# A change to a kernel

A Trainium2 kernel in raw Bass. Each change is traced through the code before it is run; then its result is given, and at the end why.

## The inputs

From the reference program:

~~~python
D_MODEL = 1024
BATCH = 1
SEQ = 1024
DEPTH = 1
N_MIXERS = 2
EPS = 1e-6
ATT_Q_HEADS = 16
ATT_KV_HEADS = 4
ATT_GROUP = ATT_Q_HEADS // ATT_KV_HEADS
ATT_HEAD_DIM = 64
WINDOW = 128
ATT_BLOCK = 128
REL_BUCKETS = 32
REL_MAX_DIST = 128
RET_HEADS = 4
RET_QK_DIM = D_MODEL // RET_HEADS
RET_V_DIM = 2 * RET_QK_DIM
RET_CHUNK = 128
ROPE_BASE = 10000.0
FFN_HIDDEN = -(-8 * D_MODEL // (3 * 256)) * 256
CHUNK = 64
N_MOD = 6
M_HEADS = 4
M_QK_DIM = 128
M_V_DIM = 256
M_QK_WIDTH = M_HEADS * M_QK_DIM
M_V_WIDTH = M_HEADS * M_V_DIM
CONV_WIDTH = 4
A_HEADS = 8
Q_LORA = 384
KV_LORA = 256
QK_NOPE = 128
QK_ROPE = 64
V_HEAD = 128
A_V_WIDTH = A_HEADS * V_HEAD
ROPE_THETA = 10000.0
Q_BLOCK = 128
N_BRANCHES = 2
IN_SIZES = (M_QK_WIDTH, M_QK_WIDTH, M_V_WIDTH, M_V_WIDTH, M_HEADS, M_HEADS,
            Q_LORA, KV_LORA, QK_ROPE, N_BRANCHES * D_MODEL)
D_IN = sum(IN_SIZES)
IN_SPLIT_POINTS = tuple(sum(IN_SIZES[:i + 1]) for i in range(len(IN_SIZES) - 1))
N_GROUPS = 4
def setup_inputs(seed=0):
    out = dict(first_inputs(seed))
    for name, value in second_inputs(seed + 1).items():
        if name != "x":
            out[name + "_2"] = value
    return out
def setup_inputs(seed=0):
    import zlib
    import numpy as np
    out = dict(_drawn_inputs(seed))
    spreads = {}
    factors = {'att_sink': 64.0,
     'mix_norm_pre': 3.931,
     'mix_norm_post': 2.864,
     'ffn_norm_pre': 2.675,
     'ffn_norm_post': 3.423,
     'mod_b_2': 3.458,
     'norm1_g_2': 8.0,
     'conv_b_2': 8.0,
     'igate_b_2': 64.0,
     'fgate_b_2': 7.545,
     'q_norm_g_2': 8.0,
     'kv_norm_g_2': 8.0,
     'w_uq_2': 3.751,
     'norm2_g_2': 5.39,
     'b_group_2': 7.762,
     'b_router_2': 8.0,
     'final_norm_g_2': 7.517}
    for name, (base, spread) in spreads.items():
        noise = np.random.default_rng([zlib.crc32(name.encode()), seed]).standard_normal(out[name].shape)
        drawn = base * np.exp(spread * noise) if base else spread * noise
        out[name] = __import__('jax').numpy.asarray(drawn.astype(out[name].dtype))
    for name, factor in factors.items():
        out[name] = (out[name] * factor).astype(out[name].dtype)
    return out
~~~

## The kernel

This version passes the check below. Parts that the changes do not touch are left out, as marked.

~~~python
from contextlib import ExitStack
import numpy as np
import concourse.bass as bass
from concourse import mybir
F32 = mybir.dt.float32
F32R = mybir.dt.float32r
I32 = mybir.dt.int32
U32 = mybir.dt.uint32
ACT = mybir.ActivationFunctionType
ALU = mybir.AluOpType
AX = mybir.AxisListType
P = 128
D = 1024
KD = D // P
S = 1024
NB = S // P
HALF = 512
# ... lines 18 to 20 left out
KIB = 1024
BASE = 16512
X_AT = BASE
A_AT = X_AT + 32 * KIB
B_AT = A_AT + 64 * KIB
W_AT = B_AT + 64 * KIB
C_AT = W_AT + 24 * KIB
FREE_AT = C_AT + 4 * KIB
# ... lines 29 to 33 left out
        self.psum = ctx.enter_context(nc.psum_tensor("psum", [P, 8, HALF], F32))
        at = C_AT
# ... lines 36 to 43 left out
    def place(self, name, shape, dt, at):
        return self.nc.alloc_sbuf_tensor_at(name, shape, dt, offset=at)
# ... lines 46 to 54 left out
        at = W_AT if raw_at else W_AT + 8 * kw
# ... lines 56 to 61 left out
    def __init__(self, chip, name, w_dram, cond_at, mod_at, places, cols=384, slots=1):
        self.chip, self.w_dram, self.cond_at, self.mod_at, self.COLS, self.slots = chip, w_dram, cond_at, mod_at, cols, slots
# ... lines 64 to 70 left out
        self.summed, self.turned = (chip.sem(f"{name}_{x}") for x in ("summed", "turned"))
# ... lines 72 to 126 left out
        at = self.mod_at
# ... lines 128 to 140 left out
def norm_modulate(chip, name, xs, n_k, n, load_x=None, update=None, gain=None, scale_col=None, shift_col=None,
# ... lines 142 to 171 left out
    with nc.Block() as block:
# ... lines 173 to 202 left out
        def _(act):
# ... lines 204 to 218 left out
            for k in range(n_k):
                if k % 2 == 0:
                    act.wait_ge(q["t"], k + 1)
                    free_ring(act, k)
                    if scale_col is not None:
                        nc.scalar.activation(full(k), tt[k % 4][:], ACT.Identity, scale=coef[:, k:k + 1],
                                             bias=chip.mod[:, shift_col + k:shift_col + k + 1]).then_inc(q["full_a"], 1)
                    else:
                        nc.scalar.activation(full(k), tt[k % 4][:], ACT.Identity, scale=coef[:, k:k + 1]).then_inc(q["full_a"], 1)
                if whole is None:
                    full_made(act, k)
                    nc.scalar.copy(hi[:, k, :], full(k)).then_inc(q["hi"], 1)
# ... lines 231 to 282 left out
def gemm(chip, name, w_dram, n_m, n_k, hi, lo, n, banks_read, on_act=None, on_dve=None, on_pool=None,
# ... lines 284 to 308 left out
    with nc.Block() as block:
# ... lines 310 to 327 left out
        def _(act):
            def split(slot, s, arrived):
                act.wait_ge(w_in[slot], arrived)
                act.wait_ge(used, s + 1)
                nc.scalar.copy(w_hi[:, slot, :], w_raw[:, slot, :]).then_inc(hi_made, 1)
# ... lines 333 to 415 left out
def project(chip, name, w_dram, n_k, hi, lo, n, y, acc, post_gain, gate_col, chunks=1, raw_at=None, load_x=None, beside=None, halves=None):
# ... lines 417 to 443 left out
    def on_act(act, j, u, sums, used, done):
# ... lines 445 to 447 left out
        if gate_col is None:
            nc.scalar.copy(tile_of(y, 2 * j + u), sums).then_inc(copied, 1)
# ... lines 450 to 511 left out
AH, AG, DH = 16, 4, 64
HPG = AH // AG
BAND = 3 * P
BIG = -8.0e30
def token_major(chip, pe, a_hi, a_lo, w_hi, w_lo, n_k, width, before, summed, bank=0):
# ... lines 517 to 525 left out
class BandWeights:
# ... lines 527 to 538 left out
    def split_hi(self, act, g, m):
        act.wait_ge(self.w_in[m % 2], (32 * g + 16 + 8 * m) if m != 1 else (16 * g + 16))
        self.nc.scalar.copy(self.hi[:, m, :], self.raw[:, m % 2, :]).then_inc(self.hi_made, 1)
# ... lines 542 to 545 left out
def opening(chip, A, h_hi, h_lo, v, bias, bias_table_dram, weights):
# ... lines 547 to 549 left out
    SH, SC = 0, KD
# ... lines 551 to 566 left out
    turned = chip.place("bias_turned", [P, AH, BAND], F32, B_AT + 32 * KIB)
# ... lines 568 to 576 left out
    with nc.Block() as block:
        @block.sync
        def _(sp):
# ... lines 580 to 602 left out
            src = bass.AP(tensor=bias_table_dram.tensor, offset=0, ap=[[1, P], [HALF, AH], [1, BAND]])
            sp.dma_start(turned[:], src).then_inc(q["spread"], 16)
            weights.load(sp, 0, 2)
        @block.gpsimd
        def _(pool):
            nc.gpsimd.memset(chip.ones[:], 1.0).then_inc(q["made"], 1)
            nc.gpsimd.memset(chip.eps[:], EPS).then_inc(q["made"], 1)
            nc.gpsimd.memset(chip.ident[:], 0.0).then_inc(q["zeroed"], 1)
            pool.wait_ge(q["zeroed"], 1)
# ... lines 612 to 660 left out
        def _(act):
# ... lines 662 to 670 left out
            nc.scalar.activation(rstd[:], chip.psum[:, 0:2, :].rearrange("p h t -> p (h t)"), ACT.Sqrt, scale=1.0 / D,
                                 bias=chip.eps[:, 0:1]).then_inc(q["root"], 1)
            act.wait_ge(q["sc_rows"], 1)
            nc.scalar.copy(sc_row[:], chip.psum[0:1, 2:4, :].rearrange("p h t -> p (h t)")).then_inc(q["sc_row"], 1)
            act.wait_ge(q["wv_in"], 16)
            nc.scalar.copy(v_hi[:], v_raw[:]).then_inc(q["v_hi"], 1)
            act.wait_ge(q["coef"], 1)
            for k in range(KD):
                if k % 2 == 0:
# ... lines 680 to 682 left out
                    nc.scalar.activation(full[k % 2][:], x[:, k, :], ACT.Identity, scale=coef[:, k:k + 1],
                                         bias=chip.mod[:, SH + k:SH + k + 1]).then_inc(q["full_a"], 1)
                full_made(act, k)
                nc.scalar.copy(h_hi[:, k, :], full[k % 2][:]).then_inc(q["hi"], 1)
# ... lines 687 to 692 left out
        def _(dve):
# ... lines 694 to 734 left out
                        dve.wait_ge(q["lo"], k - 1)
                        dve.wait_ge(q["hi"], k - 1)
                    v_.tensor_scalar(full[k % 2][:], x[:, k, :], coef[:, k:k + 1], chip.mod[:, SH + k:SH + k + 1],
                                     ALU.mult, ALU.add).then_inc(q["full_d"], 1)
                if k >= 1:
                    dve.wait_ge(q["hi"], k)
                    v_.tensor_tensor(h_lo[:, k - 1, :], full[(k - 1) % 2][:], h_hi[:, k - 1, :].bitcast(F32), ALU.subtract)\
                        .then_inc(q["lo"], 1)
            dve.wait_ge(q["spread"], 16)
            v_.tensor_copy(bias[:], turned[:, :, ::-1]).then_inc(q["bias"], 1)
# ... lines 745 to 767 stand in the diff
        body(AG - 1, False)
    def band(n):
        lo, hi = max(0, n - 1), min(NB, n + 2)
        return lo, hi - lo, (lo - (n - 1)) * P
    with nc.Block() as block:
        @block.sync
        def _(sp):
            sp.dma_start(sinks[:], sink_dram.broadcast_to([P, AH])).then_inc(sink_in, 16)
            with sp.Fori(1, AG) as g:
                for m in range(3):
                    weights.load(sp, g, m)
        @block.gpsimd
        def _(pool):
            def body(g, more):
                pool.wait_ge(logits, NU * g + 2)
                nc.gpsimd.tensor_copy(bias_g[:], bias[:, ds(HPG * g, HPG), :]).then_inc(staged, 1)
                pool.wait_ge(probs, NU * g + 1)
                pool.wait_ge(pv_done, NU * g + 1)
                nc.gpsimd.tensor_copy(vg[:], v[:, :, ds(DH * g, DH)]).then_inc(staged, 1)
                nc.gpsimd.tensor_copy(lg[:, :, 0], sinks[:, ds(HPG * g, HPG)]).then_inc(staged, 1)
                if more:
                    for m in range(3):
                        weights.split_lo(pool, g + 1, m)
            pool.wait_ge(sink_in, 16)
            groups(pool, body)
        @block.scalar
        def _(act):
            act.sem_inc(pt_made, 2)
            act.sem_inc(y_written, 2)
            act.sem_inc(probs, 1)
            def split_hi(g, m):
# ... lines 799 to 821 stand in the diff
            groups(act, body)
        @block.vector
# ... lines 824 to 843 stand in the diff
                        dve.wait_ge(scored, NU * g + u + 1)
                        nc.vector.memset(nm, 0.0).then_inc(cleared, 1)
                        nc.vector.tensor_tensor_reduce(out=lg[:, i, 1:1 + nk * P], in0=chip.psum[:, 4 + u % 2, 0:nk * P],
                                                       in1=bias_g[:, i, j0:j0 + nk * P], scale=DH ** -0.5,
                                                       scalar=lg[:, i, 0:1], op0=ALU.add, op1=ALU.max,
                                                       accum_out=mx).then_inc(logits, 1)
# ... lines 850 to 857 stand in the diff
                        if i == 0:
                            dve.wait_ge(o_turned, NB * g + n + 1)
                        dve.wait_ge(rden_made, NU * g + w + 1)
                        nc.vector.tensor_scalar(o_tm[:, n % 2, i * DH:(i + 1) * DH], chip.psum[:, w % 2, 0:DH],
                                                stats[:, RD, w % 8:w % 8 + 1], None, ALU.mult).then_inc(scaled, 1)
            groups(dve, body)
        @block.tensor
        def _(pe):
            def project_tile(g, m):
                pe.wait_ge(lo_made, 3 * g + m + 2)
                for k in range(KD):
                    for p3, (w, a) in enumerate(((w_hi, h_hi), (w_hi, h_lo), (w_lo, h_hi))):
                        for h in range(2):
                            mm = nc.tensor.matmul(chip.psum[:, BANKS[m] + h, :], w[:, m, k * P:(k + 1) * P],
                                                  a[:, k, h * HALF:(h + 1) * HALF],
# ... lines 873 to 896 stand in the diff
                        for c in range(nk):
# ... lines 898 to 915 stand in the diff
                            mm = nc.tensor.transpose(chip.psum[:, 2 + n % 2, c * P:(c + 1) * P],
                                                     o_tm[:, n % 2, c * P:(c + 1) * P], chip.ident[:])
# ... lines 918 to 924 stand in the diff
    def __init__(self, chip, name, y, hi, lo, n_k, slot=0):
        self.nc, self.y, self.hi, self.lo, self.n_k, self.slot = chip.nc, y, hi, lo, n_k, slot
        self.hi_made, self.lo_made = chip.sem(name + "_hi_made"), chip.sem(name + "_lo_made")
    def on_act(self, act):
        for k in range(self.n_k):
            self.nc.scalar.copy(self.hi[:, k, :], self.y[:, k, :]).then_inc(self.hi_made, 1)
    def on_dve(self, dve):
        for k in range(self.n_k):
            dve.wait_ge(self.hi_made, k + 1)
            self.nc.vector.tensor_tensor(self.lo[:, k, :], self.y[:, k, :], self.hi[:, k, :].bitcast(F32),
# ... lines 935 to 941 left out
def latents(chip, w_dram, h_hi, h_lo, lat):
    nc = chip.nc
    copied = chip.sem("lat_copied")
    def on_act(act, j, u, sums, used, done):
        act.wait_ge(used, done)
        nc.scalar.copy(tile_of(lat, 2 * j + u), sums).then_inc(copied, 1)
    gemm(chip, "lat", w_dram, N_LAT, KD, h_hi, h_lo, S, lambda pe, j, u: pe.wait_ge(copied, 2 * j + u + 1),
         on_act=on_act, start={"act": lambda act: act.sem_inc(copied, 2)})
def rotary_key(chip, rope_dram, fold_dram, lat1, table, key):
    nc = chip.nc
    fold = chip.place("rk_fold", [P, P], F32, W_AT + 8 * KIB)
    turned = chip.place("rk_turned", [P, S], F32, W_AT + 12 * KIB)
# ... lines 954 to 957 left out
    def on_dve(dve):
        dve.wait_ge(loaded, 32)
        nc.vector.tensor_tensor(turned[:], lat1, table[:], ALU.mult).then_inc(made, 1)
        dve.wait_ge(folded, 1)
        nc.vector.tensor_copy(key[:], chip.psum[:, 4:6, :].rearrange("p h t -> p (h t)"))
    def on_pe(pe):
        pe.wait_ge(made, 1)
        for h in range(2):
            mm = nc.tensor.matmul(chip.psum[:, 4 + h, :], fold[:], turned[:, h * HALF:(h + 1) * HALF], start=True, stop=True)
        mm.then_inc(folded, 1)
    return on_sp, on_pe, on_dve
def latent_attention(chip, w_dram, cq, ckv, table, key, y):
# ... lines 970 to 978 left out
    pr = chip.place("la_pr", [P, 2, S], F32, FREE_AT)
    pt = chip.place("la_pt", [P, 2, S], F32, FREE_AT + 8 * KIB)
    o_tm = chip.place("la_o", [P, 2, P], F32, FREE_AT + 16 * KIB)
    stats = chip.place("la_stats", [P, 5, 4], F32, FREE_AT + 17 * KIB)
    names = ("w_in", "hi_made", "lo_made", "projected", "ready", "v_summed", "v_ready", "scored", "masked", "maxed", "negmax",
             "probs", "turned", "pt_a", "pt_b", "pv_done", "rden_made", "scaled", "o_turned", "y_written")
    (w_in, hi_made, lo_made, projected, ready, v_summed, v_ready, scored, masked, maxed, negmax, probs, turned, pt_a, pt_b,
     pv_done, rden_made, scaled, o_turned, y_written) = (chip.sem("la_" + s) for s in names)
    MX, NM, RS, RD = range(4)
# ... lines 988 to 994 left out
    with nc.Block() as block:
# ... lines 996 to 1007 left out
        def _(act):
            act.sem_inc(pt_a, 2)
            act.sem_inc(y_written, 2)
            def split_hi(h):
                act.wait_ge(w_in, 16 * h + 16)
                nc.scalar.copy(w_hi[:], raw[:]).then_inc(hi_made, 1)
            def body(h, more):
                act.wait_ge(projected, 3 * h + 1)
                nc.scalar.copy(q[:], two(0)).then_inc(ready, 1)
                act.wait_ge(projected, 3 * h + 3)
                nc.scalar.copy(k[:], two(0)).then_inc(ready, 1)
                for n in range(NB):
                    act.wait_ge(v_summed, NB * h + n + 1)
                    nc.scalar.copy(v[:, n, :], chip.psum[:, 6 + n % 2, 0:P]).then_inc(v_ready, 1)
                for u in range(NB + 4):
                    if more and u == 3:
                        split_hi(h + 1)
                    if u < NB:
                        w = (u + 1) * P
                        act.wait_ge(negmax, NB * h + u + 1)
                        nc.scalar.activation(pr[:, u % 2, 0:w], two(2 * (u % 2))[:, 0:w], ACT.Exp, scale=MLA_SCALE,
                                             bias=stats[:, NM, u % 4:u % 4 + 1],
                                             accum_out=stats[:, RS, u % 4:u % 4 + 1]).then_inc(probs, 1)
                    t = u - 1
                    if 0 <= t < NB:
                        w = min(HALF, (t + 1) * P)
                        act.wait_ge(turned, NB * h + t + 1)
                        nc.scalar.copy(pt[:, t % 2, 0:w], chip.psum[:, 4, 0:w]).then_inc(pt_a, 1)
# ... lines 1036 to 1040 left out
            act.sem_inc(probs, 1)
# ... lines 1042 to 1044 left out
        def _(dve):
            dve.sem_inc(scaled, 2)
            dve.sem_inc(pt_b, 1)
            with dve.Fori(0, MH) as h:
                dve.wait_ge(projected, 3 * h + 2)
                nc.vector.tensor_tensor(qr[:], two(2), table[:], ALU.mult).then_inc(ready, 1)
                for u in range(NB + 3):
                    b = u - 3
                    if b >= 0:
                        dve.wait_ge(pv_done, NB * h + b + 1)
                        nc.vector.reciprocal(stats[:, RD, b % 4:b % 4 + 1], stats[:, RS, b % 4:b % 4 + 1]).then_inc(rden_made, 1)
                        dve.wait_ge(o_turned, NB * h + b + 1)
                        dve.wait_ge(rden_made, NB * h + b + 1)
                        nc.vector.tensor_scalar(o_tm[:, b % 2, :], chip.psum[:, 6, (b % 2) * P:(b % 2 + 1) * P],
                                                stats[:, RD, b % 4:b % 4 + 1], None, ALU.mult).then_inc(scaled, 1)
                    if u < NB:
# ... lines 1061 to 1063 left out
                        dve.wait_ge(scored, NB * h + u + 1)
# ... lines 1065 to 1068 left out
                        nc.vector.tensor_scalar(st[NM], st[MX], -MLA_SCALE, None, ALU.mult).then_inc(negmax, 1)
                    t = u - 1
                    if DEEP <= t < NB:
                        w = (t + 1) * P - HALF
                        dve.wait_ge(turned, NB * h + t + 1)
                        nc.vector.tensor_copy(pt[:, t % 2, HALF:HALF + w], chip.psum[:, 5, 0:w]).then_inc(pt_b, 1)
        @block.tensor
        def _(pe):
            pe.sem_inc(o_turned, 2)
            with pe.Fori(0, MH) as h:
                pe.wait_ge(lo_made, h + 2)
                pe.wait_ge(probs, NB * h + 1)
                for m, (w0, n_k, (a_hi, a_lo)) in enumerate(((WQ, Q_K, cq), (WR, Q_K, cq), (WK, KV_K, ckv))):
# ... lines 1082 to 1089 left out
                    mm.then_inc(projected, 1)
                pe.wait_ge(scaled, NB * h + 2)
# ... lines 1092 to 1095 left out
                for u in range(NB + 4):
                    if u < NB:
                        if u >= 2:
                            pe.wait_ge(probs, NB * h + u)
# ... lines 1100 to 1104 left out
                        mm.then_inc(scored, 1)
                    t = u - 1
                    if 0 <= t < NB:
                        pe.wait_ge(probs, NB * h + t + 2)
# ... lines 1109 to 1114 left out
                        mm.then_inc(turned, 1)
                    b = u - 2
                    if 0 <= b < NB:
# ... lines 1118 to 1122 left out
                        pe.wait_ge(scaled, NB * h + b + 2)
# ... lines 1124 to 1128 left out
                    if b >= 0:
                        pe.wait_ge(scaled, NB * h + b + 3)
# ... lines 1131 to 1134 left out
class GateRows:
    ONE, LI, F, T, B, G, M = range(7)
    def __init__(self, chip, gates, bias_dram, rows_dram, g_cols):
        self.chip, self.gates, self.bias_dram, self.rows_dram, self.g_cols = chip, gates, bias_dram, rows_dram, g_cols
        self.r = chip.place("gr_rows", [XH, 7, S], F32, X_AT + 4 * KIB)
        self.bias = chip.place("gr_bias", [XH, 2], F32, FREE_AT + 16 * KIB)
# ... lines 1141 to 1143 left out
    def start_sp(self, sp):
        sp.dma_start(self.bias[:], self.bias_dram).then_inc(self.loaded, 16)
    def start_dve(self, dve):
        dve.memset(self.r[:, self.ONE, :], 1.0).then_inc(self.step, 1)
    def on_act(self, act, j, u):
        nc, r, step = self.chip.nc, self.r, self.step
        LI, F, T, G, M = self.LI, self.F, self.T, self.G, self.M
        if (j, u) == (1, 1):
            act.wait_ge(self.loaded, 16)
            nc.scalar.activation(r[:, LI, :], self.gates[0:XH, :], ACT.Identity, bias=self.bias[:, 0:1]).then_inc(step, 1)
            nc.scalar.activation(r[:, F, :], self.gates[32:32 + XH, :], ACT.Identity, bias=self.bias[:, 1:2]).then_inc(step, 1)
# ... lines 1155 to 1157 left out
            nc.scalar.activation(r[:, T, :], r[:, T, :], ACT.Exp, scale=-1.0).then_inc(step, 1)
# ... lines 1159 to 1161 left out
        elif (j, u) == (6, 1):
            act.wait_ge(step, 13)
            nc.scalar.activation(r[:, T, :], r[:, T, :], ACT.Exp, scale=-1.0).then_inc(step, 1)
# ... lines 1165 to 1197 left out
def mlstm(chip, w_dram, wv_dram, conv_dram, rows_dram, g_cols, h_hi, h_lo, y):
# ... lines 1199 to 1228 left out
    UNITS = [(c, j) for c in range(2) for j in range(4 * c + 4)]
    NU = len(UNITS)
# ... lines 1231 to 1241 left out
    with nc.Block() as block:
# ... lines 1243 to 1256 left out
        def _(pool):
# ... lines 1258 to 1273 left out
            def body(h, more):
                pool.wait_ge(s_["y_made"], 4 * h + 1)
                nc.gpsimd.tensor_copy(g_h[:], tile_of(g_cols, h)).then_inc(s_["staged"], 1)
                for i in range(2):
                    nc.gpsimd.tensor_copy(conv[:, i, :], tile_of(conv_all, XH * i + h)).then_inc(s_["staged"], 1)
# ... lines 1279 to 1293 left out
        def _(act):
            def split_tile(h, m, first=False):
                act.wait_ge(w_in[m % 2], 32 * h + 16 + 16 * (m // 2))
                if not first:
                    act.wait_ge(s_["projected"], NT * h + m - 1)
                nc.scalar.copy(w_hi[:, m % 2, :], raw[:, m % 2, :]).then_inc(s_["hi_made"], 1)
            def split_v(h):
                act.wait_ge(s_["vw_in"], 16 * h + 16)
                nc.scalar.copy(v_hi[:], v_raw[:]).then_inc(s_["v_hi_made"], 1)
            def body(h, more):
                for i in range(2):
                    act.wait_ge(s_["projected"], NT * h + i + 1)
                    act.wait_ge(s_["padded"], 2 * h + 2)
                    nc.scalar.copy(pre[:, i, TAPS:TAPS + S], two(2 * i)).then_inc(s_["pre_made"], 1)
                split_tile(h, 2)
                split_tile(h, 3)
                for n in range(NB):
# ... lines 1311 to 1314 left out
                    nc.scalar.copy(v[:, n, :], chip.psum[:, 4 + n % 2, 0:VW]).then_inc(s_["v_ready"], 1)
                for i in range(2):
                    act.wait_ge(s_["projected"], NT * h + 3 + i)
# ... lines 1318 to 1320 left out
                for u, (c, j) in enumerate(UNITS):
# ... lines 1322 to 1326 left out
                    if u >= 2:
                        act.wait_ge(s_["weighted"], NU * h + u)
                    own = P if DIAG[u] else 0
                    at = c * HALF + t0
                    if own:
                        nc.scalar.activation(ew[:, u % 2, 0:P], m_cut[:, at:at + P], ACT.Exp, scale=-1.0,
                                             bias=g_h[:, j:j + 1]).then_inc(s_["decay"], 1)
                    if w > own:
                        nc.scalar.activation(ew[:, u % 2, own:w], m_row[:, at + own:at + w], ACT.Exp, scale=-1.0,
                                             bias=g_h[:, j:j + 1]).then_inc(s_["decay"], 1)
# ... lines 1337 to 1341 left out
        def _(dve):
            def sums_of(i, c):
                return chip.psum[:, 2 + 3 * c + i, :]
            def floor_den(h, c):
                dve.wait_ge(s_["applied"], NU * h + (4, NU)[c])
# ... lines 1347 to 1372 left out
            with dve.Fori(0, XH) as h:
                dve.wait_ge(s_["staged"], 3 * h + 3)
# ... lines 1375 to 1386 left out
                for u, (c, j) in enumerate(UNITS):
                    t0, w = span(c, j)
                    dve.wait_ge(s_["scored"], NU * h + u + 1)
                    dve.wait_ge(s_["decay"], EXPS[-1] * h + EXPS[u])
                    if u >= 2:
                        dve.wait_ge(s_["applied"], NU * h + u - 1)
# ... lines 1393 to 1399 left out
        def _(pe):
            with pe.Fori(0, XH) as h:
                def project_tile(m):
                    pe.wait_ge(s_["lo_made"], NT * h + m + 2)
                    for k in range(KD):
                        for p3, (w, a) in enumerate(((w_hi, h_hi), (w_hi, h_lo), (w_lo, h_hi))):
                            for s in range(2):
                                mm = nc.tensor.matmul(chip.psum[:, 2 * (m % 2) + s, :], w[:, m % 2, k * P:(k + 1) * P],
                                                      a[:, k, s * HALF:(s + 1) * HALF],
                                                      start=(k == 0 and p3 == 0), stop=(k == KD - 1 and p3 == 2))
                    mm.then_inc(s_["projected"], 1)
                pe.wait_ge(s_["weighted"], NU * h + 1)
# ... lines 1412 to 1423 left out
                for u in range(NU + 1):
                    if u < NU:
                        c, j = UNITS[u]
                        t0, w = span(c, j)
                        if u >= 2:
                            pe.wait_ge(s_["weighted"], NU * h + u)
                        nc.tensor.matmul(chip.psum[:, u % 2, 0:w], qk[:, 1, j * P:(j + 1) * P],
                                         qk[:, 0, c * HALF + t0:c * HALF + t0 + w], start=True, stop=True).then_inc(s_["scored"], 1)
                    if u >= 1:
# ... lines 1433 to 1435 left out
                        pe.wait_ge(s_["weighted"], NU * h + x + 2)
# ... lines 1437 to 1441 left out
def merge(chip, name, w_dram, h, branch, out, part_dram, last, halves, beside=None):
# ... lines 1443 to 1502 left out
def gated_output(chip, w_dram, hi, lo, gate_col, load_x, halves, sums_dram):
# ... lines 1504 to 1508 left out
    halved, added, squared, summed, zero_made, zeroed = \
        (chip.sem("go_" + x) for x in ("halved", "added", "squared", "summed", "zero_made", "zeroed"))
# ... lines 1511 to 1552 left out
NE = G * EPG
# ... lines 1554 to 1557 left out
def norm_route(chip, gain, scale_col, shift_col, wr_dram, br_dram, h, h_tm_dram, x_tm, slot_w, more_rows, token_ids,
# ... lines 1559 to 1566 left out
    at = W_AT + 3 * KIB
# ... lines 1568 to 1583 left out
    at = FREE_AT + 16 * KIB
# ... lines 1585 to 1606 left out
    with nc.Block() as block:
# ... lines 1608 to 1647 left out
        def _(pe):
            def turn(t):
                if t >= 2:
                    pe.wait_ge(q["copied"], t - 1)
                src, i = (x, t) if t < NB else (h, t - NB)
# ... lines 1653 to 1700 left out
        def _(act):
            def copy(t):
                act.wait_ge(q["turned"], t + 1)
                i = t - NB
                if i >= 2:
                    act.wait_ge(t_stored[i % 2], 16 * (i // 2))
                nc.scalar.copy(x_tm[:, t, :] if t < NB else tm[:, i % 2, :], two(4 + 2 * (t % 2))).then_inc(q["copied"], 1)
            def whole(n):
                for k in range(KD):
                    act.wait_ge(q["t"], KD * n + k + 1)
                    nc.scalar.activation(half(h[:, k, :], n), tt[k % 4][:], ACT.Identity, scale=coef[:, k:k + 1],
                                         bias=chip.mod[:, shift_col + k:shift_col + k + 1]).then_inc(q["whole"], 1)
# ... lines 1713 to 1736 left out
        def _(dve):
# ... lines 1738 to 1758 left out
            dve.wait_ge(q["logits"], 1)
# ... lines 1760 to 1788 left out
            v.tensor_tensor(o32[:, 3, :, :], csum[:].rearrange("p e t -> p t e"), m, ALU.subtract).then_inc(q["before"], 1)
# ... lines 1790 to 1842 left out
def expert_order():
    order, own, more = [0, 1, 2], 3, NE
# ... lines 1845 to 1852 left out
class ExpertWeights:
# ... lines 1854 to 1869 left out
    def wait_in(self, engine, i, own, more):
        e = self.order[i]
        if e >= NE:
            engine.wait_ge(more, 16 * (e - NE + 1))
# ... lines 1874 to 1887 left out
def experts(chip, raw, xg, h_tm_dram, sums_dram, more_rows, token_ids, slot_w, weights, in_blk, of_blk, combine):
# ... lines 1889 to 1891 left out
    LAST = N_BLK - 1
# ... lines 1893 to 1924 left out
    with nc.Block() as block:
# ... lines 1926 to 2024 left out
        def _(act):
            def split_g(i, n):
# ... lines 2027 to 2030 left out
                nc.scalar.copy(cols(g_hi, n), cols(raw.g_raw[i % 3], n)).then_inc(q["g_hi_made"], 1)
            def split_d(i, n):
# ... lines 2033 to 2036 left out
                nc.scalar.copy(cols(d_hi, n), cols(raw.d_raw[i % 3], n)).then_inc(q["d_hi_made"], 1)
            def split_x(i):
# ... lines 2039 to 2041 left out
                nc.scalar.copy(flat(x_hi, i), psum_x).then_inc(q["x_hi_made"], 1)
            def split_a(i):
# ... lines 2044 to 2046 left out
                nc.scalar.copy(a_hi[:, i % 2, :], psum_a(i)).then_inc(q["a_hi_made"], 1)
# ... lines 2048 to 2052 left out
            def copy_out(i):
# ... lines 2054 to 2056 left out
                nc.scalar.copy(o[:, i % 2, :], psum_o).then_inc(q["o_made"], 1)
# ... lines 2058 to 2060 left out
            for i in range(N_BLK):
                more = i < LAST
# ... lines 2063 to 2080 left out
        def _(dve):
# ... lines 2082 to 2112 left out
            for i in range(N_BLK):
                more = i < LAST
# ... lines 2115 to 2129 left out
class Combine:
    def __init__(self, chip, x_tm, gate_r, sums_dram, final_dram, out_dram):
        self.chip, self.x_tm, self.gate_r, self.sums_dram, self.final_dram, self.out_dram = \
# ... lines 2133 to 2155 left out
    def on_act(self, act):
        nc, st = self.chip.nc, self.st
        nc.scalar.activation(self.warm[:], self.chip.ones[:, 0:1], ACT.Sqrt)
        for i in range(NB):
# ... lines 2160 to 2162 left out
            nc.scalar.activation(self.sq[:], self.mixed[:, i % 2, :], ACT.Square, accum_out=st[:, 0, i:i + 1]).then_inc(self.summed, 1)
# ... lines 2164 to 2192 left out
def two_blocks(nc, A):
    with ExitStack() as ctx:
        chip = Chip(nc, ctx)
# ... lines 2196 to 2206 left out
        bias = chip.place("bias", [P, AH, BAND], F32, X_AT)
# ... lines 2208 to 2268 left out
def layouts(I):
    def feature_tiles(w, chunks=1):
        n_k, n_m = w.shape[0] // P // chunks, w.shape[1] // P
        return w.reshape(chunks, n_k, P, n_m, P).transpose(3, 0, 2, 1, 4).reshape(n_m * chunks, P, n_k * P)
    def row_tiles(w):
        return w.reshape(-1, P, w.shape[1]).transpose(1, 0, 2).reshape(P, -1)
    def columns(v):
        return v.reshape(-1, P).T
    def modulation_steps(w, width):
        return w.reshape(KD, P, -1, width).transpose(2, 1, 0, 3).reshape(-1, P, KD * width)
    def swapped(w):
        return np.concatenate([w[:, w.shape[1] // 2:], w[:, :w.shape[1] // 2]], 1)
    def zeros(*shape):
        return np.zeros(shape, np.float32)
    rel = 255 - np.arange(HALF)
    far = np.abs(rel)
    near = 8
    log_bucket = near + (np.log(np.maximum(far, 1).astype(np.float32) / np.float32(near))
                         / np.float32(np.log(128 / near)) * np.float32(near)).astype(np.int32)
    bucket = np.where(rel > 0, 16, 0) + np.where(far < near, far, np.minimum(log_bucket, 15))
    onehot = (np.arange(32)[:, None] == bucket[None]).astype(np.float32)
    outside = np.tile(np.where(far <= 128, 0.0, BIG).astype(np.float32)[None], (AH, 1))
    w_qkv = I["att_w_qkv"][0]
    q_width, kv_width = AH * DH, AG * DH
    w_q = feature_tiles(w_qkv[:, :q_width]).reshape(AG, 2, P, D)
    w_k = w_qkv[:, q_width:q_width + kv_width].reshape(D, AG, 1, DH).repeat(2, 2).reshape(D, AG * P)
    w_k = feature_tiles(w_k).reshape(AG, 1, P, D)
    fi = I["ffn_w_in"][0]
    ffn_in = np.stack([fi[:, :FFN].reshape(D, KF, P), fi[:, FFN:].reshape(D, KF, P)], 2).reshape(D, 2 * FFN)
    w = I["w_in_2"][0]
    w_mq, w_mk, w_mv, w_mo, w_gi, w_gf, w_cq, w_ckv, w_kr, w_gm, w_ga = np.split(
        w, np.cumsum([XH * P, XH * P, D, D, XH, XH, Q_K * P, KV_K * P, 64, D]), axis=1)
    w_lat = np.concatenate([w_gi, zeros(D, 32 - XH), w_gf, zeros(D, P - 32 - XH), w_kr, swapped(w_kr), w_cq, w_ckv], 1)
    uq = I["w_uq_2"][0].reshape(Q_K * P, MH, P + 64)
    ukv = I["w_ukv_2"][0].reshape(KV_K * P, MH, 2 * P)
    w_la = np.stack([np.concatenate([row_tiles(uq[:, i, :P]),
                                     row_tiles(np.concatenate([uq[:, i, P:], swapped(uq[:, i, P:])], 1)),
                                     row_tiles(ukv[:, i, :P]), row_tiles(ukv[:, i, P:])], 1) for i in range(MH)])
    inv_freq = (1.0 / (np.float32(10000.0) ** (np.arange(0, 64, 2, dtype=np.float32) / np.float32(64)))).astype(np.float32)
    angle = np.arange(S, dtype=np.float32)[:, None] * inv_freq[None]
    cos, sin = np.cos(angle).T, np.sin(angle).T
    def merge_tiles(w_gate, w_branch):
        return np.stack([feature_tiles(w_gate), feature_tiles(w_branch)], 1).reshape(2 * KD, P, D)
    t_q, t_k, t_o = feature_tiles(w_mq), feature_tiles(w_mk), feature_tiles(w_mo)
    w_ml = np.stack([np.stack([t_q[i], t_k[i], t_o[2 * i], t_o[2 * i + 1]]) for i in range(XH)]).reshape(4 * XH, P, D)
    def expert_rows(w):
        return w.reshape(NE, -1, P, w.shape[2]).transpose(0, 2, 1, 3).reshape(NE, P, -1)
    gains = [columns(I[k][0]) for k in ("mix_norm_pre", "mix_norm_post", "ffn_norm_pre", "ffn_norm_post",
                                        "norm1_g_2", "norm2_g_2", "q_norm_g_2", "kv_norm_g_2")]
    return {
        "xT": I["x"][0].T,
        "gains": np.concatenate(gains + [zeros(P, KD - Q_K - KV_K + KD)], 1),
        "mod_w": modulation_steps(I["ada_w"][0][:, :2 * D], D),
        "mod_w1": modulation_steps(I["ada_w"][0][:, 2 * D:], 512), "mod_w2": modulation_steps(I["mod_w_2"][0], 384),
# ... lines 2323 to 2329 stand in the diff
        "w_lat": feature_tiles(w_lat), "w_la": w_la,
        "rope": np.concatenate([cos, cos, -sin, sin]).astype(np.float32),
        "fold": np.tile(np.eye(64, dtype=np.float32), (2, 2)),
        "w_merge_a": merge_tiles(w_ga, I["w_branch_a_2"][0]), "w_merge_m": merge_tiles(w_gm, I["w_branch_m_2"][0]),
        "gate_bias": np.stack([I["igate_b_2"][0], I["fgate_b_2"][0]], 1),
        "w_ml": w_ml, "w_mlv": np.stack([row_tiles(w_mv[:, i * XV * P:(i + 1) * XV * P]) for i in range(XH)]),
        "conv": np.concatenate([I["conv_w_2"][0], I["conv_b_2"]], 0).reshape(TAPS + 1, 2 * XH, P).transpose(2, 1, 0),
        "w_out": feature_tiles(I["w_out_2"][0]),
        "w_route": row_tiles(np.concatenate([I["w_group_2"][0], I["w_router_2"][0]], 1)),
        "b_route": np.concatenate([I["b_group_2"], I["b_router_2"]], 1).T,
        "w_experts_gu": expert_rows(np.concatenate([I["w_expert_gate_2"][0], I["w_expert_up_2"][0]], 2)).reshape(NE * P, -1),
        "w_experts_d": expert_rows(I["w_expert_down_2"][0]).reshape(NE * P, -1),
        "final_gain": I["final_norm_g_2"].reshape(1, D),
    }
def kernel(**inputs):
# ... lines 2345 to 2348 left out
    for name, a in layouts({k: np.asarray(v) for k, v in inputs.items()}).items():
        a = np.ascontiguousarray(a)
# ... lines 2351 to 2355 left out
    return r.results[0]["out_0_dram"].reshape(1, S, D)
~~~

## The check

Each version is built for the chip and then run in the instruction-level simulator with its race detector on. The run must end, and the outputs must be finite and agree with the reference within bounds. A version can fail by a data race, a semaphore race, a deadlock, NaN or inf, wrong values, a read of memory that it has not written, or a refusal by the build. The simulator fills memory that was never written with NaN and refuses most reads of bytes that still belong to an earlier tile.

## Change 1, to the kernel above

~~~diff
--- before.py
+++ after.py
@@ -745,23 +745,24 @@
 def band_attention(chip, weights, sink_dram, h_hi, h_lo, bias, v, y):
     nc = chip.nc
     NU = NB * HPG
+    NP = NU // 2
     w_hi, w_lo, hi_made, lo_made = weights.hi, weights.lo, weights.hi_made, weights.lo_made
     q = chip.place("ba_q", [P, 2, S], F32, B_AT)
-    kz = chip.place("ba_k", [P, 2, S], F32, B_AT + 8 * KIB)
+    kd = chip.place("ba_k", [P, S], F32, B_AT + 8 * KIB)
     sinks = chip.place("ba_sinks", [P, AH], F32, FREE_AT)
     bias_g = chip.place("ba_bias", [P, HPG, BAND], F32, FREE_AT + 128)
     lg = chip.place("ba_logits", [P, HPG, BAND + 1], F32, FREE_AT + 6 * KIB + 128)
     pr = chip.place("ba_probs", [P, HPG, BAND + 1], F32, X_AT + 24 * KIB)
     stats = chip.place("ba_stats", [P, 4, 8], F32, FREE_AT + 12 * KIB + 256)
-    pt = chip.place("ba_pt", [P, 2, BAND], F32, FREE_AT + 12 * KIB + 512)
+    pt = [chip.place(f"ba_pt{u}", [P, 2, BAND], F32, at) for u, at in enumerate((FREE_AT + 12 * KIB + 512, B_AT + 12 * KIB))]
     vg = chip.place("ba_v", [P, NB, DH], F32, FREE_AT + 17 * KIB + 512)
     o_tm = chip.place("ba_o", [P, 2, HPG * DH], F32, FREE_AT + 15 * KIB + 512)
-    (sink_in, zeroed, cleared, projected, qk_ready, staged, scored, logits, negmax, probs, turned, pt_made,
+    (sink_in, cleared, projected, qk_ready, staged, scored, logits, negmax, probs, turned, pt_made,
      pv_done, rden_made, scaled, o_turned, y_written) = (chip.sem("ba_" + s) for s in (
-         "sink_in", "zeroed", "cleared", "projected", "qk_ready", "staged", "scored", "logits", "negmax",
+         "sink_in", "cleared", "projected", "qk_ready", "staged", "scored", "logits", "negmax",
          "probs", "turned", "pt_made", "pv_done", "rden_made", "scaled", "o_turned", "y_written"))
     MX, NM, RS, RD = range(4)
-    BANKS = (4, 2, 0)
+    BANKS = (4, 0, 2)
     def groups(engine, body):
         with engine.Fori(0, AG - 1) as g:
             body(g, True)
@@ -799,23 +800,23 @@
                 act.wait_ge(projected, 3 * g + m - 2)
                 weights.split_hi(act, g, m)
             def body(g, more):
-                for u in range(NU + 10):
-                    if more and u in (6, 10, 14):
-                        split_hi(g + 1, (6, 10, 14).index(u))
-                    if u < NU:
-                        n, i = divmod(u, HPG)
-                        w = 1 + band(n)[1] * P
-                        act.wait_ge(negmax, NU * g + u + 1)
-                        nc.scalar.activation(pr[:, i, 0:w], lg[:, i, 0:w], ACT.Exp, bias=stats[:, NM, u % 8:u % 8 + 1],
-                                             accum_out=stats[:, RS, u % 8:u % 8 + 1]).then_inc(probs, 1)
-                    t = u - 2
-                    if 0 <= t < NU:
-                        w = band(t // HPG)[1] * P
-                        act.wait_ge(turned, NU * g + t + 1)
-                        nc.scalar.copy(pt[:, t % 2, 0:w], chip.psum[:, 6 + t % 2, 0:w]).then_inc(pt_made, 1)
-                    b = u - 9
-                    if b >= 0 and b % HPG == 0 and b // HPG < NB:
-                        n = b // HPG
+                for p in range(NP + 3):
+                    if more and p in (3, 5, 7):
+                        split_hi(g + 1, (3, 5, 7).index(p))
+                    for u in (2 * p, 2 * p + 1):
+                        if u < NU:
+                            n, i = divmod(u, HPG)
+                            w = 1 + band(n)[1] * P
+                            act.wait_ge(negmax, NU * g + u + 1)
+                            nc.scalar.activation(pr[:, i, 0:w], lg[:, i, 0:w], ACT.Exp, bias=stats[:, NM, u % 8:u % 8 + 1],
+                                                 accum_out=stats[:, RS, u % 8:u % 8 + 1]).then_inc(probs, 1)
+                    for t in (2 * p - 2, 2 * p - 1):
+                        if 0 <= t < NU:
+                            w = band(t // HPG)[1] * P
+                            act.wait_ge(turned, NU * g + t + 1)
+                            nc.scalar.copy(pt[t // 2 % 2][:, t % 2, 0:w], chip.psum[:, 6 + t % 2, 0:w]).then_inc(pt_made, 1)
+                    n = p // 2 - 2
+                    if n >= 0 and p % 2 == 0:
                         act.wait_ge(o_turned, NB * g + n + 3)
                         nc.scalar.copy(y[:, ds(2 * g, 2), n * P:(n + 1) * P],
                                        chip.psum[:, 2 + n % 2, 0:2 * P].rearrange("p (c t) -> p c t", c=2)).then_inc(y_written, 1)
@@ -824,20 +825,16 @@
         def _(dve):
             dve.sem_inc(logits, 2)
             dve.sem_inc(scaled, 2)
-            nc.vector.memset(kz[DH:P, 0, :], 0.0).then_inc(zeroed, 1)
-            nc.vector.memset(kz[0:DH, 1, :], 0.0).then_inc(zeroed, 1)
             def body(g, more):
                 for m in range(3):
                     dve.wait_ge(projected, 3 * g + m + 1)
                     src = chip.psum[:, BANKS[m]:BANKS[m] + 2, :].rearrange("p h t -> p (h t)")
-                    if m < 2:
-                        nc.vector.tensor_copy(q[:, m, :], src).then_inc(qk_ready, 1)
-                    else:
-                        nc.vector.tensor_copy(kz[0:DH, 0, :], src[0:DH, :]).then_inc(qk_ready, 1)
-                        nc.vector.tensor_copy(kz[DH:P, 1, :], src[DH:P, :]).then_inc(qk_ready, 1)
+                    nc.vector.tensor_copy((q[:, 0, :], kd[:], q[:, 1, :])[m], src).then_inc(qk_ready, 1)
                 dve.wait_ge(staged, 3 * g + 3)
-                for u in range(NU + 4):
-                    if u < NU:
+                for p in range(NP + 2):
+                    for u in (2 * p, 2 * p + 1):
+                        if u >= NU:
+                            continue
                         n, i = divmod(u, HPG)
                         _, nk, j0 = band(n)
                         mx, nm = stats[:, MX, u % 8:u % 8 + 1], stats[:, NM, u % 8:u % 8 + 1]
@@ -850,8 +847,9 @@
                         dve.wait_ge(logits, NU * g + u + 3)
                         dve.wait_ge(cleared, NU * g + u + 1)
                         nc.vector.tensor_scalar(nm, mx, -1.0, None, ALU.mult).then_inc(negmax, 1)
-                    w = u - 4
-                    if 0 <= w:
+                    for w in (2 * p - 4, 2 * p - 3):
+                        if w < 0:
+                            continue
                         n, i = divmod(w, HPG)
                         dve.wait_ge(pv_done, NU * g + w + 2)
                         nc.vector.reciprocal(stats[:, RD, w % 8:w % 8 + 1], stats[:, RS, w % 8:w % 8 + 1]).then_inc(rden_made, 1)
@@ -873,24 +871,24 @@
                                                   start=(k == 0 and p3 == 0), stop=(k == KD - 1 and p3 == 2))
                 mm.then_inc(projected, 1)
             def body(g, more):
+                pe.wait_ge(scaled, NU * g + 2)
+                project_tile(g, 1)
                 pe.wait_ge(y_written, NB * g + 2)
-                project_tile(g, 1)
-                pe.wait_ge(scaled, NU * g + 2)
                 project_tile(g, 2)
-                for u in range(NU + 10):
-                    if more and u == NU + 1:
-                        pe.wait_ge(logits, NU * g + NU + 2)
-                        project_tile(g + 1, 0)
-                    if u < NU:
-                        n, i = divmod(u, HPG)
+                for p in range(NP + 3):
+                    if p < NP:
+                        n, m = divmod(p, 2)
                         b0, nk, _ = band(n)
-                        if u == 0:
-                            pe.wait_ge(qk_ready, 4 * g + 4)
-                        pe.wait_ge(logits, NU * g + u + 1)
-                        nc.tensor.matmul(chip.psum[:, 4 + u % 2, 0:nk * P], q[:, i // 2, n * P:(n + 1) * P],
-                                         kz[:, i % 2, b0 * P:(b0 + nk) * P], start=True, stop=True).then_inc(scored, 1)
-                    t = u - 2
-                    if 0 <= t < NU:
+                        if p < 2:
+                            pe.wait_ge(qk_ready, 3 * g + 2 + m)
+                        pe.wait_ge(logits, NU * g + 2 * p + 2)
+                        for i in range(2):
+                            rows = slice(i * DH, (i + 1) * DH)
+                            nc.tensor.matmul(chip.psum[:, 4 + i, 0:nk * P], q[rows, m, n * P:(n + 1) * P],
+                                             kd[rows, b0 * P:(b0 + nk) * P], start=True, stop=True).then_inc(scored, 1)
+                    for t in (2 * p - 2, 2 * p - 1):
+                        if not 0 <= t < NU:
+                            continue
                         i, nk = t % HPG, band(t // HPG)[1]
                         pe.wait_ge(probs, NU * g + t + 2)
                         pe.wait_ge(pt_made, NU * g + t + 1)
@@ -898,18 +896,21 @@
                             mm = nc.tensor.transpose(chip.psum[:, 6 + t % 2, c * P:(c + 1) * P],
                                                      pr[:, i, 1 + c * P:1 + (c + 1) * P], chip.ident[:])
                         mm.then_inc(turned, 1)
-                    w = u - 3
-                    if 0 <= w < NU:
+                    for w in (2 * p - 4, 2 * p - 3):
+                        if not 0 <= w < NU:
+                            continue
                         b0, nk, _ = band(w // HPG)
                         pe.wait_ge(pt_made, NU * g + w + 3)
                         pe.wait_ge(scaled, NU * g + w + 1)
                         for c in range(nk):
-                            mm = nc.tensor.matmul(chip.psum[:, w % 2, 0:DH], pt[:, w % 2, c * P:(c + 1) * P],
+                            mm = nc.tensor.matmul(chip.psum[:, w % 2, 0:DH], pt[w // 2 % 2][:, w % 2, c * P:(c + 1) * P],
                                                   vg[:, b0 + c, :], start=(c == 0), stop=(c == nk - 1))
                         mm.then_inc(pv_done, 1)
-                    b = u - 8
-                    if b >= 0 and b % HPG == 0 and b // HPG < NB:
-                        n = b // HPG
+                    if more and p == NP + 1:
+                        pe.wait_ge(logits, NU * g + NU + 2)
+                        project_tile(g + 1, 0)
+                    n = p // 2 - 2
+                    if n >= 0 and p % 2 == 0:
                         pe.wait_ge(scaled, NU * g + HPG * n + HPG + 2)
                         pe.wait_ge(y_written, NB * g + n + 1)
                         for c in range(2):
@@ -918,7 +919,6 @@
                         mm.then_inc(o_turned, 1)
             pe.sem_inc(o_turned, 2)
             pe.sem_inc(pv_done, 1)
-            pe.wait_ge(zeroed, 2)
             project_tile(0, 0)
             groups(pe, body)
 class Halves:
@@ -2323,7 +2323,7 @@
         "mod_b": np.concatenate([columns(I["ada_b"][0]), columns(I["mod_b_2"][0])], 1),
         "conds": np.concatenate([columns(I["c"][0]), columns(I["c_2"][0])], 1),
         "rel": I["rel_bias"], "onehot": onehot, "outside": outside,
-        "band_wqk": np.concatenate([w_q, w_k], 1).reshape(3 * AG, P, D),
+        "band_wqk": np.concatenate([w_q[:, 0:1], w_k, w_q[:, 1:2]], 1).reshape(3 * AG, P, D),
         "band_wv": row_tiles(w_qkv[:, q_width + kv_width:]), "sink": I["att_sink"],
         "wo": feature_tiles(I["att_w_o"][0]),
         "ffn_in": feature_tiles(ffn_in), "ffn_out": feature_tiles(I["ffn_w_out"][0], 2),
~~~

### Trace

1. The hunks in order.
- Setup: `NP = NU // 2`. `kz` [P,2,S] becomes `kd` [P,S]. `pt` becomes two tiles, at FREE_AT+12.5 KiB and B_AT+12 KiB. Semaphore `zeroed` goes. `BANKS` becomes (4, 0, 2).
- Scalar: the unit loop becomes a pair loop of NP+3 trips, with `pt[t // 2 % 2]` and the y copy at even p.
- Vector: the memsets go, there are three full copies per group, and the pair loop has NP+2 trips.
- Vector tail: w runs over 2p-4 and 2p-3.
- Tensor: the two initial waits swap, scores use 64-row operands, and `qk_ready` counts 3 per group.
- Tensor: PV reads the new `pt`, and `project_tile(g+1, 0)` and the o transposes move.
- The `zeroed` wait goes. The DRAM weight order becomes q0, k, q1.

2. Space. `kz` held B_AT+8 to +16 KiB. `kd` is 4 KiB (8 to 12), and the second `pt` is 2*384*4 = 3072 bytes (12 to 15), inside the old span. The first `pt` ends at FREE_AT+15 KiB+512, exactly where `o_tm` begins. No new bytes are taken.

3. Are the weights and rows matched? `w_q[:, 0:1]`, `w_k`, `w_q[:, 1:2]` have shapes (4,1,P,D), and the result has 3 tiles per group, reshaped to 12. The DVE tuple `(q[:, 0, :], kd[:], q[:, 1, :])[m]` uses the same order. `w_k` comes from `.repeat(2, 2)`, so each group's 128 features are the 64 key features twice, and both halves of `kd` hold k. With p = 2n+m, units 2p and 2p+1 are heads 2m and 2m+1, which are rows 0:64 and 64:128 of `q[:, m]`. The old zero halves contributed nothing, so the sums are the same.

4. Is a 64-row operand legal? Both operands start at partition 0 or both at 64, which are row-tile starts the Trainium skill allows (tensor engine page, small-K packing). Output is at most 384 fp32 columns from partition 0, inside one bank. That skill (PSUM page) warns that different row tiles must not write one bank at once. Here i=0 always writes bank 4 and i=1 bank 5, so the concurrent pair lands in separate banks. The next pair waits `logits, NU * g + 2 * p + 2`; with the initial 2 that means all units below 2p were read. Matmuls complete in program order, so `scored` rises by unit order.

5. Projection banks. m=1 now writes banks 0 and 1 after `pe.wait_ge(scaled, NU * g + 2)`: initial 2, so every earlier PV read is done. m=2 writes 2 and 3 after `y_written, NB * g + 2`, so every y copy of the group before is done. m=0 writes 4 and 5 after `logits, NU * g + NU + 2`. Reuse after projection: score p=0 waits `qk_ready` 3g+2 (q0 and kd copied, banks 4, 5, 0, 1 read), and p=1 waits 3g+3 (banks 2, 3 read). First PV is p=2 and first o transpose p=4, both later on PE. Closed.

6. Are `q` and `kd` overwritten early? The DVE copy for g+1 waits `projected` 3(g+1)+1, raised by a matmul at PE p=17, after all scores (last at p=15). PE completes matmuls in order, so the reads are finished.

7. `lg` reuse. DVE trip p writes slots of units 2p and 2p+1, last read by exp of 2p-4 and 2p-3. DVE's own `pv_done` at trip p-1 reaches only unit 2p-5. Is exp 2p-4 ordered? DVE waits `scored` for 2p; PE issued that score after transposes of 2p-4 and 2p-3 in trip p-1, each behind `probs, NU * g + t + 2`, initial 1. PE's wait for probs of 2p-3 precedes score 2p, so the chain covers both.

8. `pr` reuse. Exp of u at ACT p overwrites u-4. ACT trip p-1 waited `turned` for 2p-4 and 2p-3, so both transposes have finished. Middle p=8: exp 16 and 17 follow turned 12 and 13. Closed.

9. `pt` reuse. Unit t uses tile t//2%2 and half t%2, reused at t+4. Copy t+4 waits `turned` for t+4, a transpose at PE trip t//2+3, while PV t ran at trip t//2+2. In-order PE completion closes it. PV waits `pt_made` w+3, initial 2, so copy w itself is done. Writer and reader use the same index formula, and width nk*P agrees at n=0 (256), the middle (384) and n=7 (256).

10. PSUM 6/7 and 0/1. Transpose t waits `pt_made` t+1: copy t-2 done, same bank. PV w waits `scaled` w+1: unit w-2 read, same bank.

11. Stats slots, modulo 8. Exp u overwrites RS of u-8; its reciprocal was at DVE trip p-2, before the `negmax` of trip p that exp waits on. The DVE itself waited `rden_made`, so it is complete. NM for u is cleared after exp u-8, which step 7 orders. RS for w is written before reciprocal w: `pv_done` follows `pt_made`, then `turned`, then `probs`.

12. Deadlock. Trip p=8: PE scores 16, 17 need logits 14, 15 (DVE trip 7). Transposes 14, 15 need probs 14, 15 (ACT trip 7) and pt copies 12, 13 (ACT trip 7). PV 12, 13 needs scaled 10, 11 (DVE trip 7). DVE trip 7 needs scores 14, 15 and PV 10, 11 (PE trip 7). ACT trip 7 needs negmax 14, 15 and transposes 12, 13 (PE trip 7). At p=8, n=2: o transposes need scaled through unit 11 (DVE trip 7), and `y_written` 8g+3, y copy 0 (ACT trip 4). DVE's `o_turned` wait for n at trip 2n+2 needs o transpose n-2, PE trip 2n. All edges point backwards or to an earlier place in the same trip.

13. Ends. DVE's last p=17 does w=30, 31. PE p=17 does PV 30, 31, then the next group's m=0, which needs logits of 31 from DVE trip 15. PE p=18 gives n=7, whose `scaled` wait 32g+34 is met after DVE trip 17. ACT p=18 copies y for n=7 and nothing afterwards blocks it. Even p from 4 to 18 gives n = 0..7, eight increments each of `o_turned` and `y_written`, so group bases hold.

14. Weight splits at ACT p=3, 5, 7 keep order m=0,1,2 and need `projected` 3g+1 to 3g+3, all before this group's scores. Pool runs `split_lo` after staging, which needs only the preceding group's counts. The load ring body is left out, but its order of use is unchanged.

15. `zeroed` removal. Its only wait protected the zero halves, which no longer exist. Each byte of `kd` and each read byte of the new `pt` is written first (steps 5, 9). What earlier phases keep at B_AT+12 KiB is left out; the old `kz` write used those bytes sooner.

16. Forecast. No fault was found. The riskiest new access is the pair of 64-row score matmuls, settled by separate banks 4 and 5 and the `logits` wait; next is `lg` reuse, closed through `probs` and `scored`. Remaining doubt lies in builder treatment of fp32 row tiles, on which the Trainium skill does not say more. A pass is expected.

Verdict before the run: it passes the check (chance of passing: 88 in 100).

### Result

The version passed the check. It also gave the right result on a Trainium2 chip.

## Why change 1 passed

A near version failed with a data race:

~~~text
RaceCondition: Single-core race (core 0)
WRITE(ba_pt_589) without proper synchronization with prior op READ(ba_pt_589) which is PE instruction #392, but this WRITE is only synchronized with PE instructions through #389.
Prior Instruction I-2140 :  PE Matmult wait:S[ba_scaled]>=R[PE_tmp_2112] out=[dt.float32@psum_set:[[4096, 128], [1, 64]]] in=[dt.float32@ba_v_590_set:[[512, 128], [1, 64]], dt.float32@ba_pt_589_set:[[768, 128], [1, 128]]] start_tensor_calc=True stop_tensor_calc=False tile_size=(128, 128) tile_position=(0, 0) 
[cut]
~~~

From that version to this one:

~~~diff
--- before.py
+++ after.py
@@ -755,5 +755,5 @@
     pr = chip.place("ba_probs", [P, HPG, BAND + 1], F32, X_AT + 24 * KIB)
     stats = chip.place("ba_stats", [P, 4, 8], F32, FREE_AT + 12 * KIB + 256)
-    pt = chip.place("ba_pt", [P, 2, BAND], F32, FREE_AT + 12 * KIB + 512)
+    pt = [chip.place(f"ba_pt{u}", [P, 2, BAND], F32, at) for u, at in enumerate((FREE_AT + 12 * KIB + 512, B_AT + 12 * KIB))]
     vg = chip.place("ba_v", [P, NB, DH], F32, FREE_AT + 17 * KIB + 512)
     o_tm = chip.place("ba_o", [P, 2, HPG * DH], F32, FREE_AT + 15 * KIB + 512)
@@ -815,5 +815,5 @@
                             w = band(t // HPG)[1] * P
                             act.wait_ge(turned, NU * g + t + 1)
-                            nc.scalar.copy(pt[:, t % 2, 0:w], chip.psum[:, 6 + t % 2, 0:w]).then_inc(pt_made, 1)
+                            nc.scalar.copy(pt[t // 2 % 2][:, t % 2, 0:w], chip.psum[:, 6 + t % 2, 0:w]).then_inc(pt_made, 1)
                     n = p // 2 - 2
                     if n >= 0 and p % 2 == 0:
@@ -904,5 +904,5 @@
                         pe.wait_ge(scaled, NU * g + w + 1)
                         for c in range(nk):
-                            mm = nc.tensor.matmul(chip.psum[:, w % 2, 0:DH], pt[:, w % 2, c * P:(c + 1) * P],
+                            mm = nc.tensor.matmul(chip.psum[:, w % 2, 0:DH], pt[w // 2 % 2][:, w % 2, c * P:(c + 1) * P],
                                                   vg[:, b0 + c, :], start=(c == 0), stop=(c == nk - 1))
                         mm.then_inc(pv_done, 1)
~~~

The pair loop most easily breaks at the reuse of `pt`. In PE trip p the transposes of units 2p-2 and 2p-1 come before the PV matmuls of 2p-4 and 2p-3. The copy of unit t waits only for its own transpose, `act.wait_ge(turned, NU * g + t + 1)`.

With one tile indexed by `t % 2`, copy t overwrites the half of unit t-2, whose PV stands later in the same PE trip. The message shows this: a write of `ba_pt_589` is ordered only through PE instruction #389, while #392, a PV matmul reading that tile, follows. With `start_tensor_calc=True`, `stop_tensor_calc=False` and two-block bands at n=0, the pair is likely copy 2 against PV 0, or copy 3 against PV 1; the distance of three fits both.

`pt[t // 2 % 2][:, t % 2, 0:w]` moves reuse to t+4. Copy t+4 waits for a transpose in PE trip t//2+3, and PV t ran in trip t//2+2. The deciding rule, from the tensor engine page of the Trainium skill, is that matmuls complete in program order, so that `turned` covers the earlier PV. In the old loop, PV t-2 stood a trip before transpose t.

The trace in hindsight. The forecast was right. Step 9 decided it: reuse "at t+4", with the transpose in trip t//2+3 after PV t in trip t//2+2, recounts correctly. The simulator result settles the builder's acceptance of 64-row fp32 operands (steps 4, 16), and the right chip result supports it. Step 14 rested on the left-out load ring, and step 15 on the left-out earlier use of B_AT+12 KiB; the pass settles both for this check.

To carry over. When a loop is regrouped into pairs, recompute for each reused buffer whether the consumer of the old contents is issued before or after the instruction whose semaphore releases the next write; add slots if it falls after.
